# A change to a kernel

A Trainium2 kernel in raw Bass. Each change is traced through the code before it is run; then its result is given, and at the end why.

## The inputs

From the reference program:

~~~python
D_MODEL = 1024
BATCH = 1
SEQ = 256
DEPTH = 2
CHUNK = 64
N_META = 16
N_PAD = CHUNK - N_META
N_MIXERS = 2
RMS_EPS = 1e-6
L2_EPS = 1e-6
GDN_QK_HEADS = 8
GDN_V_HEADS = 16
GDN_HEAD_DIM = 128
GDN_CONV = 4
GDN_KEY_DIM = GDN_QK_HEADS * GDN_HEAD_DIM
GDN_VAL_DIM = GDN_V_HEADS * GDN_HEAD_DIM
GDN_QKV_DIM = 2 * GDN_KEY_DIM + GDN_VAL_DIM
GDN_IN = GDN_QKV_DIM + GDN_VAL_DIM + 2 * GDN_V_HEADS
ML_HEADS = 4
ML_QK_DIM = 128
ML_V_DIM = 256
ML_GATE_CAP = 15.0
ML_QK_TOT = ML_HEADS * ML_QK_DIM
ML_V_TOT = ML_HEADS * ML_V_DIM
ML_IN = 2 * ML_QK_TOT + 2 * ML_V_TOT + 2 * ML_HEADS
FFN_DIM = 2816
FFN_CONV = 3
N_GDN_LAYERS = (DEPTH + 1) // 2
N_ML_LAYERS = DEPTH // 2
CONV_WIDTH = 512
CONV_K = 3
SWA_HEADS = 8
SWA_KV_HEADS = 2
SWA_HEAD_DIM = 64
WINDOW = 128
SWA_BLOCK = 128
GLA_HEADS = 4
GLA_DK = 64
GLA_DV = 128
GLA_GATE_RANK = 16
GLA_GATE_TAU = 16.0
GLA_CHUNK = 64
MLA_HEADS = 4
MLA_Q_RANK = 256
MLA_KV_RANK = 128
MLA_NOPE = 64
MLA_ROPE = 32
MLA_V = 128
MLA_BLOCK = 128
def setup_inputs(seed=0):
    out = dict(first_inputs(seed))
    for name, value in second_inputs(seed + 1).items():
        if name != "x":
            out[name + "_2"] = value
    return out
def setup_inputs(seed=0):
    import zlib
    import numpy as np
    out = dict(_drawn_inputs(seed))
    spreads = {}
    factors = {'ev_sinks_2': 8.0,
     'od_gla_w_gate_2': 3.784,
     'od_gla_b_gate_2': 8.0,
     'od_gla_norm_g_2': 8.0,
     'od_mla_q_norm_g_2': 8.0,
     'od_mla_kv_norm_g_2': 8.0}
    for name, (base, spread) in spreads.items():
        noise = np.random.default_rng([zlib.crc32(name.encode()), seed]).standard_normal(out[name].shape)
        drawn = base * np.exp(spread * noise) if base else spread * noise
        out[name] = __import__('jax').numpy.asarray(drawn.astype(out[name].dtype))
    for name, factor in factors.items():
        out[name] = (out[name] * factor).astype(out[name].dtype)
    return out
~~~

## The kernel

This version passes the check below. Parts that the changes do not touch are left out, as marked.

~~~python
import math
from contextlib import ExitStack
import numpy as np
import concourse.bass as bass
# ... lines 5 to 10 stand in the diff
D = 1024
KC = D // P
N_META, SEQ = 16, 256
T1 = N_META + SEQ
T2 = SEQ
RMS_EPS = L2_EPS = 1e-6
LN_EPS = 1e-5
GK, GV, GD = 8, 16, 128
# ... lines 19 to 22 left out
GATE_CAP = 15.0
FF = 2816
# ... lines 25 to 31 stand in the diff
        self.sem, self.seen, self.key = sem, 0, key
        self.table = table.setdefault(key, {})
        self.loop = None
    def mark(self, name):
        self.seen += 1
        if self.loop:
            self.table[name] = (self.loop[0], self.seen, None, self.loop[1])
        else:
            self.table[name] = (0, self.seen, 0, 1)
        return self.sem, 1
    def repeat(self, times):
        return _Repeat(self, times)
    def at(self, name, i=None):
        if name not in self.table:
            return self.sem, 1
        base, seen, per, times = self.table[name]
        per = self.table[("per", base)] if per is None and ("per", base) in self.table else (per or 0)
        if i is None:
            return self.sem, base + (times - 1) * per + seen
        return self.sem, i * per + (base + seen)
    def before(self, i):
        base = self.table.get("loop_base", 0)
# ... lines 54 to 59 left out
        self.base = s.seen
        s.table["loop_base"] = self.base
        s.loop, s.seen = (self.base, self.times), 0
# ... lines 63 to 66 left out
        s.seen, s.loop = self.base + self.times * s.seen, None
# ... lines 68 to 76 left out
AT, _n = {}, 0
for _name, _cols in PARAMS:
    AT[_name] = (_n, _n + _cols)
# ... lines 80 to 90 left out
PHASES = [("gdn_in", "tiles", 48), ("gdn_out", "wide", 16), ("up0", "tiles", 44), ("down0", "wide", 22),
          ("ml_in", "tiles", 24), ("ml_out", "wide", 8), ("up1", "tiles", 44), ("down1", "wide", 22),
          ("ev_in", "tiles", 18), ("ev_out", "wide", 8), ("up2", "tiles", 44), ("down2", "wide", 22),
          ("od_in", "tiles", 17), ("od_out", "wide", 8), ("up3", "tiles", 44), ("down3", "wide", 22)]
FIRST_BLOCK, _n = {}, 0
for _name, _kind, _count in PHASES:
    FIRST_BLOCK[_name] = _n
    _n += _count
NBLOCKS = _n
COUNT = {n: c for n, _, c in PHASES}
# ... lines 101 to 128 left out
def lay_out(a):
    f = FF
    stream, cols = [], {}
# ... lines 132 to 137 left out
    ev, od = a["ev_w_in_2"][0], a["od_w_in_2"][0]
# ... lines 139 to 154 left out
    stream = np.concatenate(stream, 0)
# ... lines 156 to 190 left out
    mla = np.concatenate([uq.reshape(2, P, 384).transpose(1, 0, 2).reshape(P, -1),
                          swapped.reshape(2, P, 384).transpose(1, 0, 2).reshape(P, -1),
                          ukv[:, :, :64].reshape(P, 256), ukv[:, :, 64:].reshape(P, 512)], 1)
    hs = np.concatenate([a["meta_tokens"], a["x"][0]], 0).T.reshape(KC, P, T1).transpose(1, 0, 2)
    return {name: np.ascontiguousarray(v) for name, v in dict(
        stream=stream, params=params, consts=constants(), mla=mla, hs=hs.reshape(P, -1)).items()}
SHAPES = dict(stream=(NBLOCKS, P, BLOCK), params=(P, NPARAM), consts=(P, NCONST), mla=(P, 2304),
              hs=(P, KC * T1))
def build(nc, stream, params, consts, mla, hs_in, out, table):
    ctx = ExitStack()
    def sb(name, shape):
# ... lines 202 to 219 stand in the diff
        return par[0:rows, lo:lo + n]
    def cn(name, rows=P, lo=0, cols=None):
        a, b = CAT[name]
        return con[0:rows, a + lo:a + lo + cols if cols else b]
    ones, ident = cn("ones"), cn("ident")
    loaded = sem("loaded")
# ... lines 226 to 231 stand in the diff
    stored = sem("stored")
    steps = {}
    def S(phase, engine):
        key = f"{phase}_{engine}"
        if key not in steps:
            steps[key] = Steps(sem(key), table, key)
        return steps[key]
    def sp_stream(sp):
        sp.dma_start(hs[:, :, :], hs_in.rearrange("p (c t) -> p c t", t=T1)).then_inc(hs_loaded, 16)
# ... lines 241 to 264 stand in the diff
                tile(j, i)
        for j in range(n // 8 * 8, n):
# ... lines 267 to 284 stand in the diff
            with pe.Fori(0, 2) as i:
                for k in range(1, 9):
                    rows(k, i)
            for k in range(17, 22):
                rows(k)
        else:
            for k in range(n):
                rows(k)
    NORM = {}
    def pe_sum(pe, name, g, src, engine, T, n=KC, sums="norm"):
# ... lines 295 to 299 left out
    def act_scale(act, name, g, dst, T, count, eps, ready):
        act.wait_ge(*S("norm", "pe").at(name))
        nc.scalar.activation(dst, bank[g % 8][:, 0:T], ACT.Ln, bias=eps, scale=1.0 / count).then_inc(bank_free, 1)
        act.wait_ge(bank_free, 8 + g + 1)
        nc.scalar.activation(dst, dst, ACT.Exp, scale=-0.5).then_inc(*S("norm", "act").mark(f"{name}_scale"))
    def pre_pe(pe, name, g):
        pe_sum(pe, name, g, lambda m: sq[:, m, :], "act", T1)
    def pre_act(act, name, g, ready):
# ... lines 308 to 326 stand in the diff
                dve.wait_ge(block_used, last_block)
            nc.vector.tensor_copy(y[:, m, :], bank[(g - 8 + m) % 8][:, 0:T1]).then_inc(bank_free, 1)
        dve.wait_ge(*S("norm", "act").at(f"{name}_scale"))
        for m in range(KC):
            nc.vector.scalar_tensor_tensor(y[:, m, :], y[:, m, :], pv("norm_w", row * KC + m), rs[:, 1, :],
                                           ALU.mult, ALU.mult).then_inc(*S("norm", "dve").mark(f"{name}_y{m}"))
        for m in range(KC):
# ... lines 334 to 412 stand in the diff
            pe.wait_ge(conv_taken, c if i is None else i * 16 + c)
        return ready
    G, _g = {}, 0
    for name, n in (("pre0", 1), ("gdn_g", 2), ("gdn_in", 48), ("gdn_out", 8), ("post0", 1), ("pre1", 1), ("up0", 44), ("down0", 8),
# ... lines 417 to 419 left out
                    ("od_g", 1), ("od_in", 17), ("od_out", 8), ("lm2", 1), ("lv2", 1), ("up3", 44), ("down3", 8), ("lm3", 1), ("lv3", 1)):
        G[name] = _g
        _g += n
    def used_after(phase):
# ... lines 424 to 430 stand in the diff
    wk = lambda lo, n: work[:, lo:lo + n]
    ktok = wk(0, 512).rearrange("p (c d) -> p c d", c=NCH)
# ... lines 433 to 438 left out
    row = lambda n: wk(2624 + n * T1, T1)[0:GV]
# ... lines 440 to 445 left out
        for n, (lo, m) in enumerate(cols):
# ... lines 447 to 450 left out
    def gdn_gates_act(act):
        g = G["gdn_g"]
        act.wait_ge(*S("gates", "pe").at("gdn0"))
# ... lines 454 to 481 stand in the diff
        mm = nc.tensor.matmul
        pe.wait_ge(bank_free, 8 + G["gdn_out"])
# ... lines 484 to 585 left out
        m, v, a_, pl = S("gdn", "pe"), S("gdn", "dve"), S("gdn", "act"), S("gdn", "pool")
# ... lines 587 to 590 left out
        A(t_row, t_row, ACT.Exp, scale=-1.0).then_inc(*a_.mark("e"))
        A(ea[:, 0:1], pv("gdn_a_log", rows=GV), ACT.Exp).then_inc(*a_.mark("ea"))
        act.wait_ge(*a_.at("e"))
        A(t_row, t_row, ACT.Ln, bias=1.0).then_inc(*a_.mark("softplus"))
# ... lines 595 to 644 left out
    def gdn_dve(dve):
        m, v, a_, pl = S("gdn", "pe"), S("gdn", "dve"), S("gdn", "act"), S("gdn", "pool")
        tt, ts, stt = nc.vector.tensor_tensor, nc.vector.tensor_scalar, nc.vector.scalar_tensor_tensor
# ... lines 648 to 661 left out
        tt(flat(el_tok), bank[4][0:CH, 0:64], flat(G_tok), ALU.subtract).then_inc(*v.mark("el_tok"))
# ... lines 663 to 669 stand in the diff
                ts(H[a][0][0:16], G_row, EYE[0:16, 2 * i + a, :], None, ALU.mult).then_inc(*v.mark(f"selG{a}"))
                ts(H[a][1][0:16], b_row, EYE[0:16, 2 * i + a, :], None, ALU.mult).then_inc(*v.mark(f"sel{a}"))
# ... lines 672 to 719 left out
            for a in range(2):
                h = 2 * i + a
# ... lines 722 to 728 stand in the diff
            for a in range(2):
                pool.wait_ge(*a_.at(f"EG{a}", i))
                nc.gpsimd.tensor_tensor(H[a][6], qn, H[a][2], ALU.mult).then_inc(*pl.mark(f"qd{a}"))
# ... lines 732 to 755 left out
        A(i_row, i_row, ACT.Tanh, scale=1.0 / GATE_CAP).then_inc(*s.mark("i"))
        A(f_row, f_row, ACT.Tanh, scale=1.0 / GATE_CAP).then_inc(*s.mark("tf"))
# ... lines 758 to 760 left out
        A(s_row, s_row, ACT.Exp, scale=-GATE_CAP).then_inc(*s.mark("ef"))
        act.wait_ge(*s.at("ef"))
        A(s_row, s_row, ACT.Ln, bias=1.0).then_inc(*s.mark("lf"))
# ... lines 764 to 774 left out
    def ml_gates_dve(dve):
        s, a_ = S("ml", "dve"), S("ml", "act")
        ts, stt, tt = nc.vector.tensor_scalar, nc.vector.scalar_tensor_tensor, nc.vector.tensor_tensor
# ... lines 778 to 791 left out
    def ml_in_act(act):
        g0, b0 = G["ml_in"], FIRST_BLOCK["ml_in"]
        for turn in range(2):
            with act.Fori(0, (2, 1)[turn]) as i:
                for j in range(8):
# ... lines 797 to 802 stand in the diff
        pe.wait_ge(bank_free, 8 + G["ml_out"])
        pe.wait_ge(*v.at("m"))
        for b, (lo, n) in enumerate(JB):
# ... lines 806 to 841 left out
        m, v, a_, pl = S("ml", "pe"), S("ml", "dve"), S("ml", "act"), S("ml", "pool")
# ... lines 843 to 872 left out
        m, v, a_, pl = S("ml", "pe"), S("ml", "dve"), S("ml", "act"), S("ml", "pool")
        ts, stt, tt = nc.vector.tensor_scalar, nc.vector.scalar_tensor_tensor, nc.vector.tensor_tensor
# ... lines 875 to 911 left out
    X = lambda k: hs[:, k, N_META:T1]
# ... lines 913 to 921 left out
    def ln_act(act, n, which, layer):
# ... lines 923 to 926 left out
        act.wait_ge(bank_free, 8 + g + 1)
        act_scale(act, name + "v", g + 1, rs[:, 0, 0:T2], T2, D, eps_ln, None)
        for m in range(KC):
# ... lines 930 to 935 stand in the diff
        stt = nc.vector.scalar_tensor_tensor
        dve.wait_ge(block_used, last_block)
# ... lines 938 to 940 left out
        for m in range(KC):
            stt(yt(m), bank[g % 8][:, 0:T2], -1.0 / D, yt(m), ALU.mult, ALU.add).then_inc(*st.mark(f"{name}_c{m}"))
        dve.wait_ge(*st.at(f"{name}_c7"))
        nc.vector.memset(rs[:, 1, 0:1], 0.0).then_inc(bank_free, 1)
# ... lines 945 to 964 stand in the diff
        U = len(units)
        for n in range(QB):
            W = 128 * (n + 1)
# ... lines 968 to 991 left out
        m, v, a_ = S(ph, "pe"), S(ph, "dve"), S(ph, "act")
# ... lines 993 to 1006 left out
        m, v, a_ = S(ph, "pe"), S(ph, "dve"), S(ph, "act")
        ts, stt, tt = nc.vector.tensor_scalar, nc.vector.scalar_tensor_tensor, nc.vector.tensor_tensor
# ... lines 1009 to 1042 left out
        m, a_ = S("swa", "pe"), S("swa", "act")
# ... lines 1044 to 1060 left out
    def even_dve(dve):
        v, pl = S("swa", "dve"), S("swa", "pool")
        attn_dve(dve, "swa", 8, 64 ** -0.5, cn("swa_mask"), True)
        for tap in range(3):
            for t in range(4):
# ... lines 1066 to 1070 left out
                else:
                    dve.wait_ge(*v.at(f"z{t}_{tap - 1}"))
# ... lines 1073 to 1083 stand in the diff
    def odd_pe(pe):
        m, v, a_, pl = S("gla", "pe"), S("gla", "dve"), S("gla", "act"), S("gla", "pool")
# ... lines 1086 to 1121 left out
        m, v, a_, pl = S("gla", "pe"), S("gla", "dve"), S("gla", "act"), S("gla", "pool")
# ... lines 1123 to 1131 left out
        A(LB, LB, ACT.Exp, scale=-1.0).then_inc(*a_.mark("e"))
        act.wait_ge(*a_.at("e"))
        A(LB, LB, ACT.Ln, bias=1.0).then_inc(*a_.mark("ln"))
# ... lines 1135 to 1154 left out
        m, v, a_, pl = S("gla", "pe"), S("gla", "dve"), S("gla", "act"), S("gla", "pool")
        ts, stt, tt = nc.vector.tensor_scalar, nc.vector.scalar_tensor_tensor, nc.vector.tensor_tensor
# ... lines 1157 to 1190 left out
        m, v, a_, pl = S("gla", "pe"), S("gla", "dve"), S("gla", "act"), S("gla", "pool")
# ... lines 1192 to 1199 left out
    MLAW = big[:, 24:33, :].rearrange("p a b -> p (a b)")[:, 0:2304]
    def mla_pe(pe):
        m, v, a_ = S("mla", "pe"), S("mla", "dve"), S("mla", "act")
# ... lines 1203 to 1206 left out
        last = mm(bank[4][:, 0:T2], ones, csq[2], start=True, stop=True)
# ... lines 1208 to 1232 left out
        m, v, a_ = S("mla", "pe"), S("mla", "dve"), S("mla", "act")
# ... lines 1234 to 1250 left out
    def mla_dve(dve):
        m, v, a_ = S("mla", "pe"), S("mla", "dve"), S("mla", "act")
        ts, stt, tt = nc.vector.tensor_scalar, nc.vector.scalar_tensor_tensor, nc.vector.tensor_tensor
# ... lines 1254 to 1263 left out
        for h in range(4):
            bk = bank[(0, 5, 6, 7)[h]]
# ... lines 1266 to 1273 left out
    def sp_out(sp):
        o = out.rearrange("p (c t) -> p c t", t=T2)
        for m in range(KC):
            sp.wait_ge(*S("norm", "act").at(f"ln3_x{m}"))
            sp.dma_start(o[:, m, :], X(m)).then_inc(stored, 16)
        sp.wait_ge(stored, 16 * KC)
    eps_1 = con_eps[:, 0:1]
# ... lines 1281 to 1287 stand in the diff
        sp_out(sp)
    @block.gpsimd
    def _(pool):
# ... lines 1291 to 1300 left out
        ffn_pool(pool, 3, G["up3"])
    @block.scalar
    def _(act):
# ... lines 1304 to 1414 stand in the diff
def kernel(**inputs):
# ... lines 1416 to 1418 left out
    for _ in range(2):
# ... lines 1420 to 1426 left out
~~~

## The check

Each version is built for the chip and then run in the instruction-level simulator with its race detector on. The run must end, and the outputs must be finite and agree with the reference within bounds. A version can fail by a data race, a semaphore race, a deadlock, NaN or inf, wrong values, a read of memory that it has not written, or a refusal by the build. The simulator fills memory that was never written with NaN and refuses most reads of bytes that still belong to an earlier tile. The race detector takes semaphore waits and drains, with what follows from them, as order. Queue order serves between TensorE's matmuls and transposes, except in the row-tile case below; on another engine it does not order a compute instruction's write after an earlier compute instruction's read, whatever the distance. It also counts as data races, when nothing orders them, two engines on one PSUM bank and 32-partition quadrant, reads included; two matmuls from different row tiles of one tiling mode into one bank and quadrant; and two Pool instructions in which different Q7 cores both read or both write the same 16 partitions, the cores being counted from each operand's start partition. A wait on an engine's compute instruction covers its earlier compute instructions. Most reads of SBUF or PSUM bytes last written under another tensor's name are refused, padding included.

## Change 1, to the kernel above

~~~diff
--- before.py
+++ after.py
@@ -5,6 +5,7 @@
 from concourse import mybir
 from concourse.alu_op_type import AluOpType as ALU
 F32 = mybir.dt.float32
+F32R = mybir.dt.float32r
 ACT = mybir.ActivationFunctionType
 AX = mybir.AxisListType.X
 P = 128
@@ -25,7 +26,9 @@
 FC = FF // P
 ALPHA = 4.0 ** 0.25
 NEG = -1.0e30
-SLOTS = 8
+WORK = 6720
+SLOTS = 4
+AHEAD = 3
 BLOCK = 8 * P
 class Steps:
     def __init__(self, sem, table, key):
@@ -202,18 +205,24 @@
         return ctx.enter_context(nc.sbuf_tensor(name, shape, F32))
     def sem(name):
         return ctx.enter_context(nc.semaphore(name))
-    ring = sb("ring", [P, SLOTS, BLOCK])
+    def shared(name, shape, other, other_shape):
+        with nc.sbuf_tensor(name, shape, F32) as first:
+            pass
+        return first, ctx.enter_context(nc.sbuf_tensor(other, other_shape, F32R))
+    raw = sb("raw", [P, SLOTS, BLOCK])
+    whi = ctx.enter_context(nc.sbuf_tensor("whi", [P, SLOTS, BLOCK], F32R))
+    wlo = ctx.enter_context(nc.sbuf_tensor("wlo", [P, SLOTS, BLOCK], F32R))
     par = sb("par", [P, NPARAM])
     con = sb("con", [P, NCONST])
     hs = sb("hs_sb", [P, KC, T1])
-    xn = sb("xn", [P, KC, T1])
+    xf, xs = shared("xf", [P, 2 * KC, T1], "xs", [P, 2 * KC, T1])
     y = sb("y", [P, KC, T1])
     sq = sb("sq", [P, KC, T1])
     rs = sb("rs", [P, 2, T1])
-    big = sb("big", [P, 48, T1])
-    mix = sb("mix", [P, 16, T1])
+    big, hf = shared("big", [P, 48, T1], "hf", [P, 2 * FC, T1])
+    mix = sb("mix", [P, KC, T1])
     cv = sb("cv", [P, 8, T1])
-    work = sb("work", [P, 10600])
+    work = sb("work", [P, WORK])
     bank = [ctx.enter_context(nc.psum_tensor(f"bank{i}", [P, 512], F32)) for i in range(8)]
     def pv(name, k=0, n=1, rows=P):
         lo = AT[name][0] + k
@@ -226,6 +235,8 @@
     hs_loaded = sem("hs_loaded")
     mla_loaded = sem("mla_loaded")
     block_loaded = [sem(f"block_loaded{s}") for s in range(SLOTS)]
+    hi_split = sem("hi_split")
+    block_split = sem("block_split")
     block_used = sem("block_used")
     bank_free = sem("bank_free")
     conv_taken = sem("conv_taken")
@@ -241,24 +252,48 @@
         sp.dma_start(con[:, :], consts).then_inc(loaded, 16)
         sp.dma_start(par[:, :], params).then_inc(loaded, 16)
         for s in range(SLOTS):
-            sp.dma_start(ring[:, s, :], stream[s]).then_inc(block_loaded[s], 16)
+            sp.dma_start(raw[:, s, :], stream[s]).then_inc(block_loaded[s], 16)
         rounds = NBLOCKS // SLOTS
         with sp.Fori(0, rounds - 1) as r:
             for s in range(SLOTS):
-                sp.wait_ge(block_used, r * SLOTS + (s + 1))
-                sp.dma_start(ring[:, s, :], stream[(r + 1) * SLOTS + s]).then_inc(block_loaded[s], 16)
+                sp.wait_ge(block_split, r * SLOTS + (s + 1))
+                sp.dma_start(raw[:, s, :], stream[(r + 1) * SLOTS + s]).then_inc(block_loaded[s], 16)
         for n in range(rounds * SLOTS, NBLOCKS):
-            sp.wait_ge(block_used, n - SLOTS + 1)
-            sp.dma_start(ring[:, n % SLOTS, :], stream[n]).then_inc(block_loaded[n % SLOTS], 16)
-    def pe_tiles(pe, phase, g0, rhs):
+            sp.wait_ge(block_split, n - SLOTS + 1)
+            sp.dma_start(raw[:, n % SLOTS, :], stream[n]).then_inc(block_loaded[n % SLOTS], 16)
+    def split_hi(act, n, i=0):
+        s = n % SLOTS
+        act.wait_ge(block_loaded[s], i * (16 * 8 // SLOTS) + 16 * (n // SLOTS + 1))
+        if n >= SLOTS:
+            act.wait_ge(block_used, i * 8 + (n - SLOTS + 1))
+        nc.scalar.activation(whi[:, s, :], raw[:, s, :], ACT.Copy).then_inc(hi_split, 1)
+    def split_lo(dve, n, i=0):
+        s = n % SLOTS
+        dve.wait_ge(hi_split, i * 8 + (n + 1))
+        nc.vector.tensor_tensor(wlo[:, s, :], raw[:, s, :], whi[:, s, :].bitcast(F32), ALU.subtract).then_inc(block_split, 1)
+    def split_all(engine, split, phase, lo=0):
+        b0 = FIRST_BLOCK[phase] + AHEAD + lo
+        n = min(COUNT[phase] - lo, NBLOCKS - b0)
+        if n >= 16:
+            with engine.Fori(0, n // 8) as i:
+                for j in range(8):
+                    split(engine, b0 + j, i)
+        for j in range(n // 8 * 8 if n >= 16 else 0, n):
+            split(engine, b0 + j)
+    def three(out_, slot, c, hi, lo, start, stop):
+        w = slice(c * P, (c + 1) * P)
+        nc.tensor.matmul(out_, whi[:, slot, w], hi, start=start, stop=False)
+        nc.tensor.matmul(out_, whi[:, slot, w], lo, start=False, stop=False)
+        return nc.tensor.matmul(out_, wlo[:, slot, w], hi, start=False, stop=stop)
+    def pe_tiles(pe, phase, g0):
         b0, n = FIRST_BLOCK[phase], COUNT[phase]
-        def tile(j, i=0, turn=0):
-            slot, g = (b0 + j) % SLOTS, g0 + j
-            pe.wait_ge(block_loaded[slot], i * 16 + 16 * ((b0 + j) // SLOTS + 1))
+        T = T1 if b0 < FIRST_BLOCK["ev_in"] else T2
+        def tile(j, i=0):
+            g = g0 + j
+            pe.wait_ge(block_split, i * 8 + (b0 + j + 1))
             pe.wait_ge(bank_free, i * 8 + (g + 1))
             for k in range(KC):
-                last = nc.tensor.matmul(rhs_out(g, phase), ring[:, slot, k * P:(k + 1) * P], rhs(k),
-                                        start=(k == 0), stop=(k == KC - 1))
+                last = three(rhs_out(g, phase), (b0 + j) % SLOTS, k, xs[:, k, 0:T], xs[:, KC + k, 0:T], k == 0, k == KC - 1)
             last.then_inc(block_used, 1)
         with pe.Fori(0, n // 8) as i:
             for j in range(8):
@@ -267,18 +302,17 @@
             tile(j)
     def rhs_out(g, phase):
         return bank[g % 8][:, 0:T1 if FIRST_BLOCK[phase] < FIRST_BLOCK["ev_in"] else T2]
-    def pe_wide(pe, phase, g0, rhs, ready):
+    def pe_wide(pe, phase, g0, ready):
         b0, n = FIRST_BLOCK[phase], COUNT[phase]
+        T = T1 if b0 < FIRST_BLOCK["ev_in"] else T2
         pe.wait_ge(bank_free, g0 + 8)
         def rows(k, i=None):
             at = k if i is None else i * 8 + k
-            turn = 0 if i is None else i
-            slot = (b0 + k) % SLOTS
-            pe.wait_ge(block_loaded[slot], turn * 16 + 16 * ((b0 + k) // SLOTS + 1))
+            lo = n + k if i is None else i * 8 + (n + k)
+            pe.wait_ge(block_split, (0 if i is None else i * 8) + (b0 + k + 1))
             ready(pe, k, i)
             for m in range(8):
-                last = nc.tensor.matmul(rhs_out(g0 + m, phase), ring[:, slot, m * P:(m + 1) * P], rhs(at),
-                                        start=(k == 0), stop=(k == n - 1))
+                last = three(rhs_out(g0 + m, phase), (b0 + k) % SLOTS, m, hf[:, at, 0:T], hf[:, lo, 0:T], k == 0, k == n - 1)
             last.then_inc(block_used, 1)
         if n == 22:
             rows(0)
@@ -308,19 +342,40 @@
         for m in range(KC):
             ready(act, m)
             nc.scalar.activation(sq[:, m, :], hs[:, m, :], ACT.Square).then_inc(*S("norm", "act").mark(f"{name}_{m}"))
-        act_scale(act, name, g, rs[:, 0, :], T1, D, RMS_EPS, None)
+        act_scale(act, name, g, rs[:, 0, :], T1, D, eps_1, None)
+        pre_act_hi(act, name)
     def pre_dve(dve, name, row):
-        dve.wait_ge(*S("norm", "act").at(f"{name}_scale"))
-        for m in range(KC):
-            nc.vector.scalar_tensor_tensor(xn[:, m, :], hs[:, m, :], pv("norm_w", row * KC + m), rs[:, 0, :],
-                                           ALU.mult, ALU.mult).then_inc(*S("norm", "dve").mark(f"{name}_x{m}"))
+        st, a_ = S("norm", "dve"), S("norm", "act")
+        dve.wait_ge(*a_.at(f"{name}_scale"))
+        for m in range(KC):
+            nc.vector.scalar_tensor_tensor(y[:, m, :], hs[:, m, :], pv("norm_w", row * KC + m), rs[:, 0, :],
+                                           ALU.mult, ALU.mult).then_inc(*st.mark(f"{name}_x{m}"))
+        for m in range(KC):
+            dve.wait_ge(*a_.at(f"{name}_hi{m}"))
+            nc.vector.tensor_tensor(xs[:, KC + m, :], y[:, m, :], xs[:, m, :].bitcast(F32), ALU.subtract
+                                    ).then_inc(*st.mark(f"{name}_lo{m}"))
+    def pre_act_hi(act, name):
+        for m in range(KC):
+            act.wait_ge(*S("norm", "dve").at(f"{name}_x{m}"))
+            nc.scalar.activation(xs[:, m, :], y[:, m, :], ACT.Copy).then_inc(*S("norm", "act").mark(f"{name}_hi{m}"))
+    def mix_act(act, name, src, n, ready):
+        ready(act)
+        for k in range(n):
+            nc.scalar.activation(hf[:, k, 0:src(k).shape[1]], src(k), ACT.Copy).then_inc(*S("norm", "act").mark(f"{name}_hi{k}"))
+    def mix_dve(dve, name, src, n, ready):
+        ready(dve)
+        for k in range(n):
+            T = src(k).shape[1]
+            dve.wait_ge(*S("norm", "act").at(f"{name}_hi{k}"))
+            nc.vector.tensor_tensor(hf[:, n + k, 0:T], src(k), hf[:, k, 0:T].bitcast(F32), ALU.subtract
+                                    ).then_inc(*S("norm", "dve").mark(f"{name}_lo{k}"))
     def post_pe(pe, name, g):
         pe_sum(pe, name, g, lambda m: sq[:, m, :], "act", T1)
     def post_act(act, name, g):
         for m in range(KC):
             act.wait_ge(bank_free, 8 + g - 8 + m + 1)
             nc.scalar.activation(sq[:, m, :], y[:, m, :], ACT.Square).then_inc(*S("norm", "act").mark(f"{name}_{m}"))
-        act_scale(act, name, g, rs[:, 1, :], T1, D, RMS_EPS, None)
+        act_scale(act, name, g, rs[:, 1, :], T1, D, eps_1, None)
     def post_dve(dve, name, g, row, last_block):
         for m in range(KC):
             if m == 0:
@@ -334,79 +389,95 @@
             dve.wait_ge(*S("norm", "dve").at(f"{name}_y{m}"))
             nc.vector.tensor_tensor(hs[:, m, :], hs[:, m, :], y[:, m, :], ALU.add
                                     ).then_inc(*S("norm", "dve").mark(f"{name}_h{m}"))
-    def conv_pair(dve, steps_, tag, tiles, i, taps, weight, bias, T):
-        for tap in range(taps):
+    def conv_first(act, steps_, tag, tiles, taps, bias):
+        for a, (bk, slot, w) in enumerate(tiles):
+            args = dict(scale=w[:, taps - 1:taps])
+            if bias:
+                args["bias"] = w[:, taps:taps + 1]
+            nc.scalar.activation(cv[:, slot, :], bk[:, 0:T1], ACT.Identity, **args).then_inc(*steps_.mark(f"{tag}{a}"))
+    def conv_rest(dve, steps_, first, tag, tiles, i, taps):
+        for tap in range(1, taps):
             for a, (bk, slot, w) in enumerate(tiles):
-                o = cv[:, slot, 0:T]
-                if tap == 0:
-                    if bias:
-                        ins = nc.vector.tensor_scalar(o, bk[:, 0:T], w[:, taps - 1:taps], w[:, taps:taps + 1], ALU.mult, ALU.add)
-                    else:
-                        ins = nc.vector.tensor_scalar(o, bk[:, 0:T], w[:, taps - 1:taps], None, ALU.mult)
-                else:
-                    dve.wait_ge(*steps_.at(f"{tag}_{tap - 1}{a}", i))
-                    ins = nc.vector.scalar_tensor_tensor(o[:, tap:T], bk[:, 0:T - tap], w[:, taps - 1 - tap:taps - tap],
-                                                         o[:, tap:T], ALU.mult, ALU.add)
-                if tap == taps - 1:
-                    ins.then_inc(bank_free, 1)
+                o = cv[:, slot, :]
+                dve.wait_ge(*(first.at(f"{tag}{a}", i) if tap == 1 else steps_.at(f"{tag}_{tap - 1}{a}", i)))
+                ins = nc.vector.scalar_tensor_tensor(o[:, tap:T1], bk[:, 0:T1 - tap], w[:, taps - 1 - tap:taps - tap],
+                                                     o[:, tap:T1], ALU.mult, ALU.add)
+                if tap == taps - 1 and a == 1:
+                    ins.then_inc(bank_free, 2)
                 else:
                     ins.then_inc(*steps_.mark(f"{tag}_{tap}{a}"))
-    ffn_count = [0]
-    def ffn_dve(dve, f, g0):
-        st = S("ffn", "dve")
-        b0, T = FIRST_BLOCK[f"up{f}"], T1 if f < 2 else T2
-        def pair(j, i, base):
-            tiles = []
-            for a in range(2):
-                if f < 2:
-                    lo = AT[f"ffn{f}"][0]
-                    w = par[:, lo:lo + 176].rearrange("p (t k) -> p t k", k=4)[:, i * 8 + (2 * j + a) if i is not None else base + 2 * j + a, :]
-                else:
-                    w = None
-                tiles.append((bank[(g0 + base + 2 * j + a) % 8], (2 * j + a) % 8, w))
-            t = base + 2 * j
-            ii = 0 if i is None else i
-            dve.wait_ge(block_used, ii * 8 + (b0 + t + 2))
-            dve.wait_ge(conv_taken, ii * 8 + (conv0 + t + 2))
-            if f < 2:
-                conv_pair(dve, st, f"f{f}{'l' if i is not None else 't'}{j}", tiles, i, 3, None, True, T)
-            else:
-                for bk, slot, _ in tiles:
-                    nc.vector.tensor_copy(cv[:, slot, 0:T], bk[:, 0:T]).then_inc(bank_free, 1)
-        conv0 = CONV0[f"up{f}"]
-        with dve.Fori(0, 5) as i, st.repeat(5):
+    CONV0, _c = {}, 0
+    for name, n in (("gdn_in", 32), ("up0", 44), ("up1", 44), ("up2", 44), ("up3", 44)):
+        CONV0[name] = _c
+        _c += n
+    def pairs(engine, pair, steps_=None):
+        with ExitStack() as loop:
+            i = loop.enter_context(engine.Fori(0, 5))
+            if steps_:
+                loop.enter_context(steps_.repeat(5))
             for j in range(4):
                 pair(j, i, 0)
         for j in range(2):
             pair(j, None, 40)
+    def ffn_tiles(f, g0, j, i, base):
+        t = 2 * j + base
+        if f < 2:
+            lo = AT[f"ffn{f}"][0]
+            W = par[:, lo:lo + 176].rearrange("p (t k) -> p t k", k=4)
+            w = [W[:, i * 8 + (t + a) if i is not None else t + a, :] for a in range(2)]
+        else:
+            w = [None] * 2
+        return [(bank[(g0 + t + a) % 8], 2 * j + a, w[a]) for a in range(2)]
     def ffn_act(act, f, g0):
-        T, st = T1 if f < 2 else T2, S("ffn", "act")
-        def pair(j, ii, base):
-            act.wait_ge(bank_free, ii * 8 + (8 + g0 + base + 2 * j + 1))
-            o = cv[:, (2 * j) % 8, 0:T]
-            nc.scalar.activation(o, o, ACT.Silu).then_inc(*st.mark(f"silu{f}_{base}_{j}"))
-        with act.Fori(0, 5) as i, st.repeat(5):
-            for j in range(4):
-                pair(j, i, 0)
-        for j in range(2):
-            pair(j, 0, 40)
+        st, b0, c0 = S("ffn", "act"), FIRST_BLOCK[f"up{f}"], CONV0[f"up{f}"]
+        def pair(j, i, base):
+            t, ii = base + 2 * j, 0 if i is None else i
+            tiles = ffn_tiles(f, g0, j, i, base)
+            act.wait_ge(block_used, ii * 8 + (b0 + t + 2))
+            act.wait_ge(conv_taken, ii * 8 + (c0 + t + 2))
+            if f < 2:
+                conv_first(act, st, f"f{f}_{base}_{j}", tiles, 3, True)
+                split_hi(act, b0 + t + AHEAD, ii)
+                split_hi(act, b0 + t + AHEAD + 1, ii)
+                act.wait_ge(bank_free, ii * 8 + (8 + g0 + t + 2))
+                o = cv[:, 2 * j, :]
+                nc.scalar.activation(o, o, ACT.Silu).then_inc(*st.mark(f"silu{f}_{base}_{j}"))
+            else:
+                nc.scalar.activation(cv[:, 2 * j, 0:T2], tiles[0][0][:, 0:T2], ACT.Silu).then_inc(*st.mark(f"silu{f}_{base}_{j}"))
+                split_hi(act, b0 + t + AHEAD, ii)
+                split_hi(act, b0 + t + AHEAD + 1, ii)
+        pairs(act, pair, st)
+    def ffn_dve(dve, f, g0):
+        st, b0 = S("ffn", "dve"), FIRST_BLOCK[f"up{f}"]
+        def pair(j, i, base):
+            t, ii = base + 2 * j, 0 if i is None else i
+            tiles = ffn_tiles(f, g0, j, i, base)
+            if f < 2:
+                conv_rest(dve, st, S("ffn", "act"), f"f{f}_{base}_{j}", tiles, i, 3)
+            else:
+                dve.wait_ge(*S("ffn", "act").at(f"silu{f}_{base}_{j}", i))
+                nc.vector.tensor_tensor(cv[:, 2 * j + 1, 0:T2], cv[:, 2 * j, 0:T2], tiles[1][0][:, 0:T2], ALU.mult).then_inc(bank_free, 2)
+            split_lo(dve, b0 + t + AHEAD, ii)
+            split_lo(dve, b0 + t + AHEAD + 1, ii)
+        pairs(dve, pair, st)
     def ffn_pool(pool, f, g0):
-        T, st = T1 if f < 2 else T2, S("ffn", "act")
+        st, T = S("ffn", "pool"), T1 if f < 2 else T2
         def pair(j, i, base):
             ii = 0 if i is None else i
-            pool.wait_ge(*st.at(f"silu{f}_{base}_{j}", i))
-            pool.wait_ge(bank_free, ii * 8 + (8 + g0 + base + 2 * j + 2))
-            o = big[:, i * 4 + j if i is not None else base // 2 + j, 0:T]
-            nc.gpsimd.tensor_tensor(o, cv[:, 2 * j, 0:T], cv[:, 2 * j + 1, 0:T], ALU.mult).then_inc(conv_taken, 2)
-        with pool.Fori(0, 5) as i:
-            for j in range(4):
-                pair(j, i, 0)
-        for j in range(2):
-            pair(j, None, 40)
-    CONV0, _c = {}, 0
-    for name, n in (("gdn_in", 48), ("up0", 44), ("up1", 44), ("up2", 44), ("up3", 44)):
-        CONV0[name] = _c
-        _c += n
+            k = base // 2 + j
+            h = cv[:, 2 * j + 1, 0:T]
+            hi = hf[:, k if i is None else i * 4 + k, 0:T]
+            lo = hf[:, FC + k if i is None else i * 4 + (FC + k), 0:T]
+            if f < 2:
+                pool.wait_ge(*S("ffn", "act").at(f"silu{f}_{base}_{j}", i))
+                nc.gpsimd.tensor_tensor(h, cv[:, 2 * j, 0:T], h, ALU.mult).then_inc(*st.mark(f"h{f}_{base}_{j}"))
+                pool.wait_ge(*st.at(f"h{f}_{base}_{j}", i))
+            else:
+                pool.wait_ge(bank_free, ii * 8 + (8 + g0 + base + 2 * j + 2))
+            nc.gpsimd.tensor_copy(hi, h).then_inc(*st.mark(f"hi{f}_{base}_{j}"))
+            pool.wait_ge(*st.at(f"hi{f}_{base}_{j}", i))
+            nc.gpsimd.tensor_tensor(lo, h, hi.bitcast(F32), ALU.subtract).then_inc(conv_taken, 2)
+        pairs(pool, pair, st)
     def ffn_ready(f):
         def ready(pe, k, i):
             c = 8 + CONV0[f"up{f}"] + 2 * (k + 1)
@@ -424,7 +495,7 @@
         return FIRST_BLOCK[phase] + COUNT[phase]
     ch = lambda ap: ap.rearrange("p (c t) -> p c t", c=NCH)
     H = [[buf[:, s, :] for s in range(KC)] for buf in (y, sq)]
-    TT, UU, X1 = ([xn[:, a * 4 + s, :] for a in range(2)] for s in range(3))
+    TT, UU, X1 = ([xf[:, a * 4 + s, :] for a in range(2)] for s in range(3))
     qn, kn, kk, kq = (cv[:, s, :] for s in range(4))
     vst = [cv[:, 4, :], cv[:, 5, :]]
     qss, kss = cv[:, 6, :], cv[:, 7, :]
@@ -454,28 +525,36 @@
         nc.scalar.activation(b_row, bank[g % 8][0:GV, 0:T1], ACT.Sigmoid).then_inc(bank_free, 1)
         act.wait_ge(*S("gates", "pe").at("gdn1"))
         nc.scalar.activation(u_row, bank[(g + 1) % 8][0:GV, 0:T1], ACT.Identity, bias=pv("gdn_dt", rows=GV)).then_inc(bank_free, 1)
-    def gdn_in_dve(dve):
-        st, g0, b0, c0 = S("gin", "dve"), G["gdn_in"], FIRST_BLOCK["gdn_in"], CONV0["gdn_in"]
+    def gdn_in_tiles(j, i):
         lo = AT["gdn_conv"][0]
         W = par[:, lo:lo + 128].rearrange("p (t k) -> p t k", k=4)
+        return [(bank[(G["gdn_in"] + 2 * j + a) % 8], 2 * j + a, W[:, i * 8 + (2 * j + a), :]) for a in range(2)]
+    def gdn_in_dve(dve):
+        st, g0, b0 = S("gin", "dve"), G["gdn_in"], FIRST_BLOCK["gdn_in"]
         dve.wait_ge(bank_free, 8 + g0)
         with dve.Fori(0, 4) as i, st.repeat(4):
             for j in range(4):
-                dve.wait_ge(block_used, i * 8 + (b0 + 2 * j + 2))
-                dve.wait_ge(conv_taken, i * 8 + (c0 + 2 * j + 2))
-                tiles = [(bank[(g0 + 2 * j + a) % 8], 2 * j + a, W[:, i * 8 + (2 * j + a), :]) for a in range(2)]
-                conv_pair(dve, st, f"c{j}", tiles, i, 4, None, False, T1)
-        with dve.Fori(0, 2) as i:
+                conv_rest(dve, st, S("gin", "act"), f"c{j}", gdn_in_tiles(j, i), i, 4)
+                split_lo(dve, b0 + 2 * j + AHEAD, i)
+                split_lo(dve, b0 + 2 * j + AHEAD + 1, i)
+        split_all(dve, split_lo, "gdn_in", 32)
+    def gdn_in_act(act):
+        st, g0, b0, c0 = S("gin", "act"), G["gdn_in"], FIRST_BLOCK["gdn_in"], CONV0["gdn_in"]
+        with act.Fori(0, 4) as i, st.repeat(4):
+            for j in range(4):
+                act.wait_ge(block_used, i * 8 + (b0 + 2 * j + 2))
+                act.wait_ge(conv_taken, i * 8 + (c0 + 2 * j + 2))
+                conv_first(act, st, f"c{j}", gdn_in_tiles(j, i), 4, False)
+                split_hi(act, b0 + 2 * j + AHEAD, i)
+                split_hi(act, b0 + 2 * j + AHEAD + 1, i)
+                act.wait_ge(bank_free, i * 8 + (8 + g0 + 2 * j + 2))
+                for a in range(2):
+                    nc.scalar.activation(big[:, i * 8 + (2 * j + a), :], cv[:, 2 * j + a, :], ACT.Silu).then_inc(conv_taken, 1)
+        with act.Fori(0, 2) as i:
             for j in range(8):
-                dve.wait_ge(block_used, i * 8 + (b0 + 32 + j + 1))
-                dve.wait_ge(conv_taken, i * 8 + (c0 + 32 + j + 1))
-                nc.vector.tensor_copy(cv[:, j, :], bank[(g0 + j) % 8][:, 0:T1]).then_inc(bank_free, 1)
-    def gdn_in_act(act):
-        g0 = G["gdn_in"]
-        with act.Fori(0, 6) as i:
-            for j in range(8):
-                act.wait_ge(bank_free, i * 8 + (8 + g0 + j + 1))
-                nc.scalar.activation(big[:, i * 8 + j, :], cv[:, j, :], ACT.Silu).then_inc(conv_taken, 1)
+                act.wait_ge(block_used, i * 8 + (b0 + 32 + j + 1))
+                nc.scalar.activation(big[:, i * 8 + (32 + j), :], bank[(g0 + 32 + j) % 8][:, 0:T1], ACT.Silu).then_inc(bank_free, 1)
+                split_hi(act, b0 + 32 + j + AHEAD, i)
     def gdn_pe(pe):
         m, v, a_ = S("gdn", "pe"), S("gdn", "dve"), S("gdn", "act")
         pl = S("gdn", "pool")
@@ -663,7 +742,7 @@
         dve.wait_ge(*a_.at("eG"))
         stt(flat(nbe_tok), flat(nbe_tok), -1.0, flat(b_tok), ALU.mult, ALU.mult).then_inc(*v.mark("nbe"))
         with dve.Fori(0, GK) as i, v.repeat(GK):
-            dve.wait_ge(conv_taken, 8 + 48)
+            dve.wait_ge(bank_free, 8 + G["gdn_out"])
             tt(qss, big[:, i, :], big[:, i, :], ALU.mult).then_inc(*v.mark("sq_q"))
             tt(kss, big[:, i + 8, :], big[:, i + 8, :], ALU.mult).then_inc(*v.mark("squares"))
             for a in range(2):
@@ -722,7 +801,7 @@
                 dve.wait_ge(*a_.at(f"or{a}", i))
                 tt(H[a][7], bank[(4, 7)[a]][:, 0:T1], H[a][3], ALU.mult).then_inc(*v.mark(f"on{a}"))
                 dve.wait_ge(*v.at(f"on{a}", i))
-                stt(mix[:, h, :], H[a][7], pv("gdn_norm"), big[:, h + 32, :], ALU.mult, ALU.mult).then_inc(*v.mark(f"o{a}"))
+                stt(big[:, h + 32, :], H[a][7], pv("gdn_norm"), big[:, h + 32, :], ALU.mult, ALU.mult).then_inc(*v.mark(f"o{a}"))
     def gdn_pool(pool):
         m, v, a_, pl = S("gdn", "pe"), S("gdn", "dve"), S("gdn", "act"), S("gdn", "pool")
         with pool.Fori(0, GK) as i, pl.repeat(GK):
@@ -797,6 +876,7 @@
                     act.wait_ge(block_used, i * 8 + (b0 + 16 * turn + j + 1))
                     nc.scalar.activation(big[:, i * 8 + (16 * turn + j), :], bank[(g0 + j) % 8][:, 0:T1],
                                          (ACT.Copy, ACT.Sigmoid)[turn]).then_inc(bank_free, 1)
+                    split_hi(act, b0 + 16 * turn + j + AHEAD, i)
     def ml_pe(pe):
         m, v, a_, pl = S("ml", "pe"), S("ml", "dve"), S("ml", "act"), S("ml", "pool")
         mm = nc.tensor.matmul
@@ -930,6 +1010,18 @@
             act.wait_ge(*S("norm", "dve").at(f"{name}_g{m}"))
             nc.scalar.activation(X(m), yt(m), ACT.Identity, bias=pv(which, (2 * layer + 1) * KC + m)
                                  ).then_inc(*S("norm", "act").mark(f"{name}_x{m}"))
+        if n < 3:
+            x_act(act, name)
+    def x_act(act, name):
+        for m in range(KC):
+            if name != "b2":
+                act.wait_ge(*S("norm", "act").at(f"{name}_x{m}"))
+            nc.scalar.activation(xs[:, m, 0:T2], X(m), ACT.Copy).then_inc(*S("norm", "act").mark(f"{name}_hi{m}"))
+    def x_dve(dve, name):
+        for m in range(KC):
+            dve.wait_ge(*S("norm", "act").at(f"{name}_hi{m}"))
+            nc.vector.tensor_tensor(xs[:, KC + m, 0:T2], X(m), xs[:, m, 0:T2].bitcast(F32), ALU.subtract
+                                    ).then_inc(*S("norm", "dve").mark(f"{name}_lo{m}"))
     def ln_dve(dve, n, which, layer, last_block):
         name, g = f"ln{n}", G[f"lm{n}"]
         st = S("norm", "dve")
@@ -945,20 +1037,24 @@
         dve.wait_ge(*S("norm", "act").at(f"{name}v_scale"))
         for m in range(KC):
             stt(yt(m), yt(m), pv(which, 2 * layer * KC + m), rs[:, 0, 0:T2], ALU.mult, ALU.mult).then_inc(*st.mark(f"{name}_g{m}"))
+        if n < 3:
+            x_dve(dve, name)
     def in_act(act, phase, kinds):
         g0, b0 = G[phase], FIRST_BLOCK[phase]
         for t, (fn, scale) in enumerate(kinds):
             act.wait_ge(block_used, b0 + t + 1)
             nc.scalar.activation(big[:, t, 0:T2], bank[(g0 + t) % 8][:, 0:T2], fn, scale=scale).then_inc(bank_free, 1)
+            split_hi(act, b0 + t + AHEAD)
     QB = 2
     probs = work[:, 0:2048]
     ptr = work[:, 2048:4096]
     st8 = lambda k: work[:, 4096 + 8 * k:4104 + 8 * k]
     qrot = [work[0:96, 4160 + h * T2:4160 + (h + 1) * T2] for h in range(4)]
     krot = [work[0:96, 5184 + h * T2:5184 + (h + 1) * T2] for h in range(4)]
-    vmla = work[:, 6208:7232].rearrange("p (b d) -> p b d", b=2)
-    vswa = work[:, 7232:7488].rearrange("p (b d) -> p b d", b=2)
-    krr, tmp96 = work[0:96, 7488:7744], work[0:96, 7744:8000]
+    spare = big[:, 18:24, :].rearrange("p a b -> p (a b)")
+    vmla = spare[:, 0:1024].rearrange("p (b d) -> p b d", b=2)
+    vswa = spare[:, 1024:1280].rearrange("p (b d) -> p b d", b=2)
+    krr, tmp96 = work[0:96, 6208:6464], work[0:96, 6464:6720]
     def attn_pe(pe, ph, units, vtok, width, slots):
         m, v, a_ = S(ph, "pe"), S(ph, "dve"), S(ph, "act")
         mm = nc.tensor.matmul
@@ -1073,11 +1169,12 @@
                     nc.vector.scalar_tensor_tensor(o[:, tap:], z[:, 0:T2 - tap], w, o[:, tap:], ALU.mult, ALU.add
                                                    ).then_inc(*v.mark(f"z{t}_{tap}"))
     GR, NG = 16, T2 // 16
-    LA, LB, RR = (xn[:, 2 * s:2 * s + 2, 0:T2] for s in range(3))
-    QG = xn[:, 6:8, 0:T2]
+    LA, LB, RR = (xf[:, 2 * s:2 * s + 2, 0:T2] for s in range(3))
+    QG = xf[:, 6:8, 0:T2]
     KG = [y[:, 2 * s:2 * s + 2, 0:T2] for s in range(4)]
-    gp = [work[:, 8000 + h * 384:8384 + h * 384] for h in range(4)]
-    vg = work[:, 9536:10560].rearrange("p (b d) -> p b d", b=2)
+    last_tiles = big[:, 33:48, :].rearrange("p a b -> p (a b)")
+    gp = [last_tiles[:, h * 384:384 + h * 384] for h in range(4)]
+    vg = last_tiles[:, 1536:2560].rearrange("p (b d) -> p b d", b=2)
     go = [sq[:, h, 0:T2] for h in range(4)]
     gs = [sq[:, 4 + h, 0:T2] for h in range(4)]
     glow = cv[0:16, 0, 0:T2]
@@ -1281,7 +1378,17 @@
     eps_q = con_eps[:, 1:2]
     eps_ln = con_eps[:, 2:3]
     block = ctx.enter_context(nc.Block())
-    xk = lambda k: xn[:, k, :]
+    xk = lambda k: y[:, k, :]
+    def mix_ready(name):
+        return lambda pe, k, i: pe.wait_ge(*S("norm", "dve").at(f"{name}_lo{k}"))
+    def even_done(e):
+        e.wait_ge(*S("swa", "pool").at("y3"))
+        e.wait_ge(*S("swa", "act").at("out1"))
+    def odd_done(e):
+        e.wait_ge(*S("gla", "dve").at("o3"))
+        e.wait_ge(*S("mla", "act").at("out1"))
+    mix1 = lambda k: mix[:, k, :]
+    mix2 = lambda k: mix[:, k, 0:T2]
     @block.sync
     def _(sp):
         sp_stream(sp)
@@ -1304,111 +1411,140 @@
         act.wait_ge(hs_loaded, 16)
         act.wait_ge(loaded, 32)
         act.wait_ge(*S("init", "pool").at("epsq"))
+        for n in range(AHEAD):
+            split_hi(act, n)
         pre_act(act, "pre0", G["pre0"], lambda act, m: None)
         gdn_gates_act(act)
         gdn_in_act(act)
         gdn_act(act)
+        mix_act(act, "gdn", lambda k: big[:, 32 + k, :], 16, lambda e: e.wait_ge(*S("gdn", "dve").at("o1")))
+        split_all(act, split_hi, "gdn_out")
         post_act(act, "post0", G["post0"])
         pre_act(act, "pre1", G["pre1"], lambda act, m: act.wait_ge(*S("norm", "dve").at(f"post0_h{m}")))
         ffn_act(act, 0, G["up0"])
+        split_all(act, split_hi, "down0")
         post_act(act, "post1", G["post1"])
         pre_act(act, "pre2", G["pre2"], lambda act, m: act.wait_ge(*S("norm", "dve").at(f"post1_h{m}")))
         ml_gates_act(act)
         ml_in_act(act)
         ml_act(act)
+        mix_act(act, "ml", mix1, 8, lambda e: e.wait_ge(*S("ml", "dve").at("o31")))
+        split_all(act, split_hi, "ml_out")
         post_act(act, "post2", G["post2"])
         pre_act(act, "pre3", G["pre3"], lambda act, m: act.wait_ge(*S("norm", "dve").at(f"post2_h{m}")))
         ffn_act(act, 1, G["up1"])
+        split_all(act, split_hi, "down1")
         post_act(act, "post3", G["post3"])
-        act.wait_ge(*S("norm", "dve").at("post3_h7"))
-        act.dma_start(MLAW, mla).then_inc(mla_loaded, 16)
+        x_act(act, "b2")
         in_act(act, "ev_in", [(ACT.Copy, 1.0)] * 18)
         even_act(act)
+        mix_act(act, "ev", mix2, 8, even_done)
+        split_all(act, split_hi, "ev_out")
         ln_act(act, 0, "ln_mix", 0)
         ffn_act(act, 2, G["up2"])
+        split_all(act, split_hi, "down2")
         ln_act(act, 1, "ln_ffn", 0)
+        act.wait_ge(block_used, used_after("down2"))
+        act.dma_start(MLAW, mla).then_inc(mla_loaded, 16)
         odd_gate_act(act)
         in_act(act, "od_in", [(ACT.Copy, 0.125)] * 2 + [(ACT.Copy, 1.0)] * 6 + [(ACT.Silu, 1.0)] * 4 + [(ACT.Copy, 1.0)] * 5)
         odd_act(act)
+        mix_act(act, "od", mix2, 8, odd_done)
+        split_all(act, split_hi, "od_out")
         ln_act(act, 2, "ln_mix", 1)
         ffn_act(act, 3, G["up3"])
+        split_all(act, split_hi, "down3")
         ln_act(act, 3, "ln_ffn", 1)
     @block.vector
     def _(dve):
         nc.vector.memset(rs[:, 0, 0:1], 0.0).then_inc(bank_free, 8)
         nc.vector.memset(rs[:, 1, 0:1], 0.0).then_inc(conv_taken, 8)
         dve.wait_ge(loaded, 32)
+        for n in range(AHEAD):
+            split_lo(dve, n)
         pre_dve(dve, "pre0", 0)
         gdn_in_dve(dve)
         gdn_dve(dve)
+        mix_dve(dve, "gdn", lambda k: big[:, 32 + k, :], 16, lambda e: e.wait_ge(*S("gdn", "dve").at("o1")))
+        split_all(dve, split_lo, "gdn_out")
         post_dve(dve, "post0", G["post0"], 1, used_after("gdn_out"))
         pre_dve(dve, "pre1", 2)
         ffn_dve(dve, 0, G["up0"])
+        split_all(dve, split_lo, "down0")
         post_dve(dve, "post1", G["post1"], 3, used_after("down0"))
         pre_dve(dve, "pre2", 4)
         ml_gates_dve(dve)
+        split_all(dve, split_lo, "ml_in")
         ml_dve(dve)
+        mix_dve(dve, "ml", mix1, 8, lambda e: e.wait_ge(*S("ml", "dve").at("o31")))
+        split_all(dve, split_lo, "ml_out")
         post_dve(dve, "post2", G["post2"], 5, used_after("ml_out"))
         pre_dve(dve, "pre3", 6)
         ffn_dve(dve, 1, G["up1"])
+        split_all(dve, split_lo, "down1")
         post_dve(dve, "post3", G["post3"], 7, used_after("down1"))
+        x_dve(dve, "b2")
+        split_all(dve, split_lo, "ev_in")
         even_dve(dve)
+        mix_dve(dve, "ev", mix2, 8, even_done)
+        split_all(dve, split_lo, "ev_out")
         ln_dve(dve, 0, "ln_mix", 0, used_after("ev_out"))
         ffn_dve(dve, 2, G["up2"])
+        split_all(dve, split_lo, "down2")
         ln_dve(dve, 1, "ln_ffn", 0, used_after("down2"))
+        split_all(dve, split_lo, "od_in")
         odd_dve(dve)
+        mix_dve(dve, "od", mix2, 8, odd_done)
+        split_all(dve, split_lo, "od_out")
         ln_dve(dve, 2, "ln_mix", 1, used_after("od_out"))
         ffn_dve(dve, 3, G["up3"])
+        split_all(dve, split_lo, "down3")
         ln_dve(dve, 3, "ln_ffn", 1, used_after("down3"))
     @block.tensor
     def _(pe):
         pe.wait_ge(loaded, 32)
         pre_pe(pe, "pre0", G["pre0"])
-        pe.wait_ge(*S("norm", "dve").at("pre0_x7"))
+        pe.wait_ge(*S("norm", "dve").at("pre0_lo7"))
         gates_pe(pe, "gdn", G["gdn_g"], ((0, 16), (16, 16)), "gdn_gates", 32, T1, xk)
-        pe_tiles(pe, "gdn_in", G["gdn_in"], xk)
+        pe_tiles(pe, "gdn_in", G["gdn_in"])
         gdn_pe(pe)
-        pe_wide(pe, "gdn_out", G["gdn_out"], lambda k: mix[:, k, :], lambda pe, k, i: None)
+        pe_wide(pe, "gdn_out", G["gdn_out"], mix_ready("gdn"))
         post_pe(pe, "post0", G["post0"])
         pre_pe(pe, "pre1", G["pre1"])
-        pe.wait_ge(*S("norm", "dve").at("pre1_x7"))
-        pe_tiles(pe, "up0", G["up0"], xk)
-        pe_wide(pe, "down0", G["down0"], lambda k: big[:, k, :], ffn_ready(0))
+        pe.wait_ge(*S("norm", "dve").at("pre1_lo7"))
+        pe_tiles(pe, "up0", G["up0"])
+        pe_wide(pe, "down0", G["down0"], ffn_ready(0))
         post_pe(pe, "post1", G["post1"])
         pre_pe(pe, "pre2", G["pre2"])
-        pe.wait_ge(*S("norm", "dve").at("pre2_x7"))
+        pe.wait_ge(*S("norm", "dve").at("pre2_lo7"))
         gates_pe(pe, "ml", G["ml_g"], ((0, 4), (4, 4)), "ml_gates", 8, T1, xk)
-        pe_tiles(pe, "ml_in", G["ml_in"], xk)
+        pe_tiles(pe, "ml_in", G["ml_in"])
         ml_pe(pe)
-        pe.wait_ge(*S("ml", "dve").at("o31"))
-        pe_wide(pe, "ml_out", G["ml_out"], lambda k: mix[:, k, :], lambda pe, k, i: None)
+        pe_wide(pe, "ml_out", G["ml_out"], mix_ready("ml"))
         post_pe(pe, "post2", G["post2"])
         pre_pe(pe, "pre3", G["pre3"])
-        pe.wait_ge(*S("norm", "dve").at("pre3_x7"))
-        pe_tiles(pe, "up1", G["up1"], xk)
-        pe_wide(pe, "down1", G["down1"], lambda k: big[:, k, :], ffn_ready(1))
+        pe.wait_ge(*S("norm", "dve").at("pre3_lo7"))
+        pe_tiles(pe, "up1", G["up1"])
+        pe_wide(pe, "down1", G["down1"], ffn_ready(1))
         post_pe(pe, "post3", G["post3"])
-        pe.wait_ge(*S("norm", "dve").at("post3_h7"))
-        pe_tiles(pe, "ev_in", G["ev_in"], X)
+        pe.wait_ge(*S("norm", "dve").at("b2_lo7"))
+        pe_tiles(pe, "ev_in", G["ev_in"])
         even_pe(pe)
-        pe.wait_ge(*S("swa", "pool").at("y3"))
-        pe.wait_ge(*S("swa", "act").at("out1"))
-        pe_wide(pe, "ev_out", G["ev_out"], lambda k: mix[:, k, 0:T2], lambda pe, k, i: None)
+        pe_wide(pe, "ev_out", G["ev_out"], mix_ready("ev"))
         ln_pe(pe, 0)
-        pe.wait_ge(*S("norm", "act").at("ln0_x7"))
-        pe_tiles(pe, "up2", G["up2"], X)
-        pe_wide(pe, "down2", G["down2"], lambda k: big[:, k, 0:T2], ffn_ready(2))
+        pe.wait_ge(*S("norm", "dve").at("ln0_lo7"))
+        pe_tiles(pe, "up2", G["up2"])
+        pe_wide(pe, "down2", G["down2"], ffn_ready(2))
         ln_pe(pe, 1)
-        pe.wait_ge(*S("norm", "act").at("ln1_x7"))
+        pe.wait_ge(*S("norm", "dve").at("ln1_lo7"))
         gates_pe(pe, "od", G["od_g"], ((0, 16),), "g_low", 16, T2, X)
-        pe_tiles(pe, "od_in", G["od_in"], X)
+        pe_tiles(pe, "od_in", G["od_in"])
         odd_pe(pe)
-        pe.wait_ge(*S("gla", "dve").at("o3"))
-        pe_wide(pe, "od_out", G["od_out"], lambda k: mix[:, k, 0:T2], lambda pe, k, i: None)
+        pe_wide(pe, "od_out", G["od_out"], mix_ready("od"))
         ln_pe(pe, 2)
-        pe.wait_ge(*S("norm", "act").at("ln2_x7"))
-        pe_tiles(pe, "up3", G["up3"], X)
-        pe_wide(pe, "down3", G["down3"], lambda k: big[:, k, 0:T2], ffn_ready(3))
+        pe.wait_ge(*S("norm", "dve").at("ln2_lo7"))
+        pe_tiles(pe, "up3", G["up3"])
+        pe_wide(pe, "down3", G["down3"], ffn_ready(3))
         ln_pe(pe, 3)
     ctx.close()
 INPUTS = ["stream", "params", "consts", "mla", "hs"]
~~~

### Trace

**Step 1. The hunks in order.**
- Constants: `SLOTS` 8 to 4, `AHEAD = 3`, `WORK = 6720`, and dtype F32R.
- Buffers: `raw`/`whi`/`wlo` replace `ring`. `xf`/`xs` and `big`/`hf` are placed on the same bytes. `mix` falls from 16 tiles to 8.
- Semaphores: `hi_split` (ACT) and `block_split` (DVE) are added. SP now waits on `block_split`.
- `split_hi`, `split_lo`, `split_all` and `three` are new. `pe_tiles` and `pe_wide` use `three`.
- `pre_*` writes `y`, then `xs` hi and lo. `mix_act`/`mix_dve` write `hf`.
- Convolutions: tap 0 goes to ACT and later taps to DVE. FFN loops are rewritten, and Pool writes `hf`. `CONV0` for `gdn_in` is 32.
- GDN output goes to `big[32+h]`. `ml_in_act` and `in_act` gain splits.
- `x_act`/`x_dve` are new. Attention and GLA scratch moves into `big` and `xf`.
- Engine programs: new calls are added. The ACT wait on `post3_h7` and its MLA DMA leave that spot.

**Step 2. Space and sharing.** Printed buffers, in bytes per partition: old 190496, new 49152 + 8704 + 17408 + 17408 + 2176 + 47872 + 8704 + 8704 + 26880 = 187008. The total shrinks.
`big` has 48 tiles and `hf` has 44, so if the freed address is reused, tiles 44..47 of `big` lie on `mix[0..3]`. Does anything use both at once? GDN uses `big[44..47]` and now writes its result there, not to `mix`. ML uses only `big` 0..23. `last_tiles` uses 2560 of its floats, ending inside tile 42. The lifetimes are disjoint in the printed lines.

**Step 3. Weight ring.** NBLOCKS = 130 + 98 + 92 + 91 = 411. `rounds` is 102: the loop loads up to block 407 and the tail loads 408..410. A reload of raw slot s waits `block_split` past the old block; DVE waited `hi_split` for it, so both readers are done. `whi` slot reuse waits `block_used >= n-3`, and PE itself waited `block_split`, so the DVE read is also covered.
In the GDN loop with j=0, n is 3, so `if n >= SLOTS` drops the wait even for i=1 (real block 11, needing `block_used` 8). The line above, `act.wait_ge(block_used, i * 8 + (b0 + 2 * j + 2))`, gives 10, which is enough. `block_loaded` steps 32 per 8 blocks on 4 slots: right.

**Step 4. Split counts and deadlock.** Pair t needs `block_split` t+2; the preceding pair has split through index t+2, a count of t+3. For t=0 the three prologue splits serve. GDN: 32 in pairs, then 16 in each engine's last loop, ending with block 50. `gdn_out` begins at 48, needs 51 next, and `split_all` starts at 51. For `down3`, FIRST is 389, so n = min(22, 411-392) = 19: two turns of 8, then 16, 17, 18. `ml_in` gives 24 and `ev_in` 18 on both engines. DVE does `conv_rest` before `split_lo`, so ACT's following `bank_free` wait has no cycle.

**Step 5. Convolution banks.** ACT reads bank a and marks `tag a`; DVE tap 1 waits for it, so the two engines are ordered per bank. The last tap with a=1 does `then_inc(bank_free, 2)`, covering the earlier a=0 tap on DVE. PE for tile g waits g+1. First trip: ACT waits 8+g0+2, met by the first pair. In turn 3 the last wait is 8+g0+32, so ACT's z increments cannot mix with DVE's.
For f≥2, DVE waits `silu` before reading the second bank and frees both. Closed.

**Step 6. `cv` and `conv_taken`.** GDN adds 32, and `up0` starts with `c0` = 32. Pair 0 waits 34 with 40 present; pair t=8 waits 42, exactly the first Pool increment of 2. The Pool chain h, hi, lo has waits between each. GDN itself now waits `bank_free 8 + G["gdn_out"]`, incremented last by ACT after its Silu reads of `cv`. Sound.

**Step 7. `y` and `xs` in `pre_*`.** DVE writes `y[m]` after reading it in `post` adds. Queue order would not serve, but `pre_act` waits `post0_h{m}` before squaring, and DVE waits the resulting scale. ACT hi waits `_x{m}`; DVE lo waits `_hi{m}`; PE waits `_lo7`. `eps_1` replaces a float; its memset value lies in left-out lines.

**Step 8. `hf` in `mix_*`.** GDN: reads `big` 32..47, writes `hf` 0..31 after `o1` of the last turn. ML waits `o31`. Even and odd wait both branches' final marks, whose definitions are left out. `hf` is written under its own name before PE reads it.

**Step 9. MLA load.** It now waits `block_used` through `down2`, so PE's `hf` reads are finished before the DMA overwrites tiles 24..32.

**Step 10. `x_act` for "b2".** Who orders ACT's read of `hs` after DVE's last update?
The writer: `nc.vector.tensor_tensor(hs[:, m, :], hs[:, m, :], y[:, m, :], ALU.add)` with mark `post3_h{m}`. It follows `dve.wait_ge(...at(f"{name}_scale"))` and eight multiplies by `rs[:, 1, :]`.
The reader: `nc.scalar.activation(xs[:, m, 0:T2], X(m), ACT.Copy)`, where `X` is `hs[:, k, N_META:T1]`. Its only wait is under `if name != "b2"`, so it is skipped.
The ACT program reads `post_act(act, "post3", ...)` then `x_act(act, "b2")`. The last waits in `post_act` are on PE's sum, and `bank_free` after ACT's own Ln. Both precede the `post3_scale` mark, whereas DVE's adds follow that mark. No earlier ACT wait can cover them.
The old `act.wait_ge(*S("norm", "dve").at("post3_h7"))` stood here and is deleted. For m=0, ACT may read tile 0 immediately after finishing scale, while DVE is still at its first multiply. Tiles 1..7 are equally unordered.

**Step 11. Does something later rescue it?** `x_dve` waits `_hi{m}`, ordering ACT before DVE's lo, not DVE's add before ACT. PE waits `b2_lo7`, after the damage. For `ln0` to `ln2` the guarded wait on `_x{m}` is present, so only b2 is open. The hi part would come from the stale residual; lo would then absorb part of the difference in rounded form, but the access is unordered either way.

**Step 12. Operand legality.** Both matmul operands in `three` are F32R, produced by instructions with F32R outputs. Subtractions read them through an F32 view in SBUF. Pool touches only SBUF. The Trainium skill does not say more about float32r matmul rules, so a refusal remains a small possibility.

**Step 13. Weighing.** The unordered DVE write and ACT read of `hs` between `post3` and `ev_in` exists on every schedule. The ring, bank and `cv` protocols held up, and no deadlock was found. Wrong values could follow from the same spot, but a detector of unordered accesses should meet the race first. The forecast is a data race on `hs_sb`.

Verdict before the run: it fails with a data race (chance of passing: 4 in 100).

### Result

The version failed with a data race.

~~~text
RaceCondition: Single-core race (core 0)
WRITE(hs_sb) without proper synchronization with prior op READ(hs_sb) which is Activation instruction #917, but this WRITE is only synchronized with Activation instructions through #916.
Prior Instruction I-2562 : ACT Activation out=[dt.float32r@xs_set:[[4352, 128], [1, 256]]] in=[dt.float32@hs_sb_set+16:[[2176, 128], [1, 256]], 0, 1, 0] func=ActivationFunctionType.Copy  update:S[norm_act]++1
Current Instruction I-5317 : DVE TensorTensor wait:S[norm_dve]>=137 out=[dt.float32@hs_sb_set:[[2176, 128], [1, 272]]] in=[dt.float32@hs_sb_set:[[2176, 128], [1, 272]], dt.float32@y_set:[[2176, 128], [1, 272]]] op=AluOpType.add  update:S[norm_dve]++1
~~~

## Trying a fix

Step 10 found it: I-2562 is the b2 Copy in `x_act` reading tile 0 of `hs_sb`, ACT #917; I-5317 is the `post3_h0` add, unordered with it. The repair must order each Copy after its own add, so `x_act` is the place.

~~~diff
--- before.py
+++ after.py
@@ -1015,5 +1015,7 @@
     def x_act(act, name):
         for m in range(KC):
-            if name != "b2":
+            if name == "b2":
+                act.wait_ge(*S("norm", "dve").at(f"post3_h{m}"))
+            else:
                 act.wait_ge(*S("norm", "act").at(f"{name}_x{m}"))
             nc.scalar.activation(xs[:, m, 0:T2], X(m), ACT.Copy).then_inc(*S("norm", "act").mark(f"{name}_hi{m}"))
~~~

Each b2 Copy now waits for the add that writes its tile. DVE issues all eight `post3_h` adds before `x_dve`, so no cycle arises, and no count or buffer size changes. `x_dve` reads after both. The risk is a second fault in the even and odd layers: scratch moved to `spare`, `last_tiles` and `xf`, whose writers are partly left out, may touch bytes still in use or last written as `hf` or `xs`. Chance of passing: 70 in 100.

The patched version passed the check.

The run confirms that ordering each b2 Copy after its own add closes the race, and no second fault showed in the scratch that the try doubted; the patched version was not run on a chip. The patch cures the fault with one wait per tile, so the Copy of tile 0 need not wait for the add of tile 7. It gives up no part of the change. The caller, before `x_act(act, "b2")`, would be another place.

## Why change 1 failed

The rule is the check's: a write by one engine and a read of the same bytes by another need a wait or a drain, or what follows from one, between them. Before the change ACT made no such copy: PE waited for `post3_h7` before reading `X`, and ACT waited for it before its MLA load.

The Trainium skill's overview page says that engines run in parallel and are ordered only by semaphores, so a chip could read the old residual too. The later lo part, `X(m)` minus hi, may offset much of that; the size of the error was not measured.

The trace in hindsight. The forecast was right. Step 10 decided it, naming the read, the add and the deleted wait. Step 11 rightly found nothing later that orders them. The passing run of the patched version settles the open doubts for the simulator: the tail of `big` over `mix` in step 2, the epsilon tile in step 7, the branch marks in step 8 and the F32R operands in step 12. Steps 2, 7 and 8 rested partly on left-out lines.

To carry over. When a change gives an engine a new read of a buffer that another engine updates in place, find what orders that read after the last update: a wait of the reading engine on it, or an earlier wait or drain from which the order follows. Look hardest where a wait nearby is deleted or moved. Where a helper skips its wait for one name, that order must come from elsewhere, for instance from a wait in the caller.
